# A change to a kernel

A Trainium2 kernel in Tile. Each change is traced through the code before it is run; then its result is given, and at the end why.

## The inputs

From the reference program:

~~~python
D_MODEL = 2048
BATCH = 1
SEQ = 256
DEPTH = 1
HEAD_DIM = 128
ATTN_GROUPS = ((128, 1), (512, 4), (2048, 16))
N_GROUPS = 3
ATTN_HEADS_PER_GROUP = 8
ATTN_QKV_WIDTH = N_GROUPS * ATTN_HEADS_PER_GROUP * HEAD_DIM
ATTN_OUT_WIDTH = ATTN_HEADS_PER_GROUP * HEAD_DIM
HGRN_HEADS = 8
HGRN_KEY_DIM = 128
HGRN_VAL_DIM = 128
HGRN_WIDTH = HGRN_HEADS * HGRN_KEY_DIM
HGRN_CHUNK = 64
ROPE_THETA = 10000.0
NORM_EPS = 1e-6
D_FF = -(-8 * D_MODEL // (3 * 256)) * 256
IN_COLS = 3 * ATTN_QKV_WIDTH + 4 * HGRN_WIDTH + 2 * D_MODEL
kernel_name = "hybrid_dilated_attn_hgrn2_gated_block"
_drawn_inputs = setup_inputs
def setup_inputs(seed: int = 0) -> dict:
    key = jax.random.key(seed)
    ks = jax.random.split(key, 16)
    f32 = jnp.float32
    def w(k, shape, fan_in):
        return jax.random.normal(k, shape, f32) * (fan_in ** -0.5)
    def gain(k, shape):
        return 1.0 + 0.02 * jax.random.normal(k, shape, f32)
    return {
        "x": jax.random.normal(ks[0], (BATCH, SEQ, D_MODEL), f32),
        "w_in": w(ks[1], (DEPTH, D_MODEL, IN_COLS), D_MODEL),
        "w_attn_branch": w(ks[2], (DEPTH, ATTN_OUT_WIDTH, D_MODEL), ATTN_OUT_WIDTH),
        "w_hgrn_branch": w(ks[3], (DEPTH, HGRN_HEADS * HGRN_VAL_DIM, D_MODEL), HGRN_HEADS * HGRN_VAL_DIM),
        "w_mix_out": w(ks[4], (DEPTH, D_MODEL, D_MODEL), D_MODEL),
        "hgrn_lower_bounds": 0.1 * jax.random.normal(ks[5], (DEPTH + 1, HGRN_WIDTH), f32),
        "hgrn_norm_gain": gain(ks[6], (DEPTH, HGRN_HEADS * HGRN_VAL_DIM)),
        "norm_mix_pre": gain(ks[7], (DEPTH, D_MODEL)),
        "norm_mix_post": gain(ks[8], (DEPTH, D_MODEL)),
        "w_ffn_gate_up": w(ks[9], (DEPTH, D_MODEL, 2 * D_FF), D_MODEL),
        "w_ffn_down": w(ks[10], (DEPTH, D_FF, D_MODEL), D_FF),
        "norm_ffn_pre": gain(ks[11], (DEPTH, D_MODEL)),
        "norm_ffn_post": gain(ks[12], (DEPTH, D_MODEL)),
    }
def setup_inputs(seed=0):
    import zlib
    import numpy as np
    out = dict(_drawn_inputs(seed))
    spreads = {}
    factors = {'hgrn_lower_bounds': 5.505,
     'hgrn_norm_gain': 3.56,
     'norm_mix_post': 3.467,
     'norm_ffn_pre': 3.494,
     'norm_ffn_post': 5.042}
    for name, (base, spread) in spreads.items():
        noise = np.random.default_rng([zlib.crc32(name.encode()), seed]).standard_normal(out[name].shape)
        drawn = base * np.exp(spread * noise) if base else spread * noise
        out[name] = __import__('jax').numpy.asarray(drawn.astype(out[name].dtype))
    for name, factor in factors.items():
        out[name] = (out[name] * factor).astype(out[name].dtype)
    return out
~~~

## The kernel

This version passes the check below. Parts that the changes do not touch are left out, as marked.

~~~python
from collections import deque
from contextlib import ExitStack
from itertools import product
import numpy as np
import concourse.bacc as bacc
import concourse.bass as bass
import concourse.tile as tile
from concourse import mybir
from concourse._compat import with_exitstack
from concourse.bass_utils import run_bass_kernel_spmd
from concourse.masks import make_identity
F32 = mybir.dt.float32
# ... lines 13 to 17 left out
P = 128
S = 256
D = 2048
KD = D // P
# ... lines 22 to 28 left out
COL_Q, COL_K, COL_V = 0, 3072, 6144
COL_QR, COL_FR, COL_IR, COL_GR = 9216, 10240, 11264, 12288
COL_GA, COL_GB = 13312, 15360
H7 = (0, 1, 2)
PLAIN = [(m, 0) for m in range(KD // 2)]
GATE_UP = [(3, 0), (4, 0), (0, 1), (5, 0), (1, 1), (6, 0), (2, 1), (7, 0)]
FOUR = [(4, 0), (0, 1), (5, 0), (1, 1), (6, 0), (2, 1), (3, 1), (7, 0)]
MIX = [
    [(2, 0), (3, 0), (4, 0), (0, 1), (5, 0), (6, 0), (1, 1), (7, 0)],
    [(2, 0), (3, 0), (0, 1), (4, 0), (1, 1), (5, 0), (6, 0), (7, 0)],
]
GATE_UP3 = [(3, 0), (4, 0), (0, 2), (5, 0), (1, 1), (6, 0), (2, 2), (7, 0)]
# ... lines 41 to 47 stand in the diff
        self.kind, self.w, self.nk, self.col = kind, w, nk, col
        self.xs, self.evac = xs, evac
        self.pre, self.mid, self.post = pre, mid, post
        self.per = 4 if kind == "W" else 2
        self.width = 1024 // self.per
        self.steps = nk // self.per
        self.banks = None
class Wide:
    def __init__(self, w, cols, order, xs, seven, evac, flip, prep=None, pre=None, mid=None,
                 turn=None, halves=False):
        self.w, self.cols, self.order, self.xs, self.seven = w, cols, order, xs, seven
        self.evac, self.flip, self.prep, self.pre, self.mid = evac, flip, prep, pre, mid
        self.turn, self.halves, self.post = turn, halves, None
        self.last7 = max((i for i, (m, s) in enumerate(order) if s), default=None)
        self.bank, self.open, self.rest = {}, set(), None
# ... lines 63 to 71 left out
def tile_hybrid_block(ctx: ExitStack, tc: tile.TileContext, t, out):
    nc = tc.nc
    PSUM = bass.MemoryType.PSUM
    cpool = ctx.enter_context(tc.tile_pool(name="cpool", bufs=1, reuse_waits="tile"))
    stream = ctx.enter_context(tc.tile_pool(name="stream", bufs=1, reuse_waits="tile"))
    rpool = ctx.enter_context(tc.tile_pool(name="rpool", bufs=1, reuse_waits="tile"))
    hpool = ctx.enter_context(tc.tile_pool(name="hpool", bufs=1, reuse_waits="tile"))
    accp = ctx.enter_context(tc.tile_pool(name="accp", bufs=4, space=PSUM))
    auxp = ctx.enter_context(tc.tile_pool(name="auxp", bufs=4, space=PSUM))
    ctx.enter_context(tc.manual_schedule())
    serial = [0]
    def nm(s):
        serial[0] += 1
        return f"{s}_{serial[0]}"
    def rslot(s):
        return rpool.tile([P, 1024], F32R, tag="r", bufs=16, name=nm(s))
    def hslot(s):
        return hpool.tile([P, 2, 512], F32, tag="h", bufs=4, name=nm(s))
# ... lines 90 to 93 left out
    def p3(s, dtype, n, bufs, tag=None):
        return wide_pool[-1].tile([P, n], dtype, tag=tag or s, bufs=bufs, name=nm(s))
    def small(s, n=8, bufs=6):
        return cpool.tile([P, n], F32, tag=f"small{n}", bufs=bufs, name=nm(s))
    def mm(ps, lhsT, rhs, start, stop):
        nc.tensor.matmul(ps, lhsT, rhs, start=start, stop=stop, skip_group_check=True)
# ... lines 100 to 103 left out
        nc.scalar.activation(y, ss, AF.Ln, scale=1.0 / n, bias=bias[0])
        nc.scalar.activation(y, y, AF.Exp, scale=-0.5)
# ... lines 106 to 131 left out
    colg = cpool.tile([P, 48], F32, name="colg")
    r1c = cpool.tile([P, 2], F32, name="r1c")
# ... lines 134 to 138 left out
    dram = ctx.enter_context(
        tc.tile_pool(name="dram", bufs=1, space=bass.MemoryType.DRAM, reuse_waits="tile")
    )
    ph1 = ExitStack()
    kp = ph1.enter_context(tc.tile_pool(name="kp", bufs=1, reuse_waits="tile"))
    amask = kp.tile([P, 2, 512], F32, name="amask")
# ... lines 145 to 148 left out
    ph0 = ExitStack()
    wide_pool = [ph0.enter_context(tc.tile_pool(name="p0", bufs=1, reuse_waits="tile"))]
    cs = wide_pool[0].tile([P, 2, S], F32, name="cs")
    gainr = []
    fp = []
    def fslot(s):
        return fp[0].tile([P, 1024], F32, tag="f", bufs=N_F, name=nm(s))
    def ptile(s):
        pool, n = (wide_pool[-1], 2) if wide_pool else (fp[0], 5)
        return pool.tile([P, 512], F32, tag="p", bufs=n, name=nm(s))
    def end_phase0():
        flush(evacs)
        ph0.close()
        wide_pool.pop()
        fp.append(ph1.enter_context(tc.tile_pool(name="fp", bufs=1, reuse_waits="tile")))
        attnT.append(Split("attnT", 8))
        recT.append(Split("recT", 8))
    blocks, chunks, wides, steps = [], [], [], []
    items_pre = {}
    items, slots, loaded = [], [], [0]
    def add(*args, **kw):
        b = Block(*args, **kw)
        blocks.append(b)
        for c in range(b.steps):
            j = len(chunks)
            if c % 2 == 0:
# ... lines 175 to 191 stand in the diff
        wides.append(b)
        for i in range(len(b.order)):
            n = len(steps)
            slots.append(lambda n=n: load_wide(n))
            items.append((steps, n, len(slots) - 1))
            steps.append([b, i, None, None])
# ... lines 198 to 201 left out
    def raw_slot():
        return stream.tile([P, 2048], F32, tag="raw", bufs=N_RAW, name=nm("raw"))
    def load_pair(j):
        raw = raw_slot()
        for i in range(2):
            b, c = chunks[j + i][:2]
            dst = chunks[j + i][2] = raw[:, i * 1024 : (i + 1) * 1024]
            rows = b.per * P
            src = b.w[c * rows : (c + 1) * rows, b.col : b.col + b.width]
            nc.sync.dma_start(
                dst.rearrange("p (k c) -> p k c", k=b.per),
                src.rearrange("(k p) c -> p k c", p=P),
            )
    def load_wide(n, pieces=None):
# ... lines 216 to 219 left out
        raw = steps[n][2]
        if by7 == 2:
            pieces = ((0, (1,)), (1, (0, 1)))
            nc.sync.dma_start(raw[:, :512], pre[n][:, :512])
        for g, ks in pieces or ((0, (0, 1)), (1, (0, 1))):
            at = g * 1024 + ks[0] * 512
            src = b.w[
# ... lines 227 to 232 left out
    pre, pre_in = {}, {}
    def weight_sums(jobs):
        def pieces(n):
            b, i = steps[n][:2]
            m = b.order[i][0]
            return [
                b.w[(2 * m + k) * P : (2 * m + k + 1) * P, b.cols[g] : b.cols[g] + 512]
                for g, k in product(range(2), repeat=2)
            ]
        def copy(n, lo):
            if lo == 0:
                pre[n] = dram.tile([P, 2048], F32, name=nm("presum"))
            r = pieces(n)
            for at, q in ((1, 0), (2, 0), (0, 1), (3, 3))[lo : lo + 2]:
                nc.gpsimd.dma_start(pre[n][:, at * 512 : (at + 1) * 512], r[q])
        def add(n, to, src):
            nc.gpsimd.dma_start(pre[n][:, to * 512 : (to + 1) * 512], src, accum_op=OP.add)
        stages = (
            (lambda n: copy(n, 0), lambda n: copy(n, 2)),
            (lambda n: add(n, 1, pieces(n)[1]), lambda n: add(n, 2, pieces(n)[2])),
            (lambda n: add(n, 0, pre[n][:, 1024:1536]),),
            (lambda n: add(n, 3, pre[n][:, :512]),),
        )
        for at in range(len(jobs) + 3):
            for lag in (3, 2, 1, 0):
                for part in stages[lag]:
                    if 0 <= at - lag < len(jobs):
                        part(jobs[at - lag])
                    yield
            yield
            yield
    def weight_sums_beside(jobs, slot):
        for n in jobs:
            x = [slot("pre") for _ in range(2)]
            b, i = steps[n][:2]
            m = b.order[i][0]
            r = [x[g][:, c * 512 : (c + 1) * 512] for g, c in ((0, 1), (0, 0), (1, 0), (1, 1))]
            for q, (g, k) in enumerate(product(range(2), repeat=2)):
                rows = slice((2 * m + k) * P, (2 * m + k + 1) * P)
                nc.gpsimd.dma_start(r[q], b.w[rows, b.cols[g] : b.cols[g] + 512])
            for _ in range(4):
                yield
            for at, (to, by) in enumerate(((2, 0), (0, 1), (1, 2), (3, 1))):
                nc.vector.tensor_add(r[to], r[to], r[by])
                if at % 2:
                    yield
            pre[n] = dram.tile([P, 2048], F32, name=nm("presum"))
            for g in range(2):
                nc.gpsimd.dma_start(pre[n][:, g * 1024 : (g + 1) * 1024], x[g])
            for _ in range(3):
                yield
# ... lines 284 to 289 left out
    def ahead_of_time(i):
        kind, n = items[i][:2]
# ... lines 292 to 298 left out
    def split(i):
        if i < len(items):
            kind, n = items[i][:2]
            (split_wide if kind is steps else split_chunk)(n)
# ... lines 303 to 307 left out
    def multiply(i):
        kind, n = items[i][:2]
# ... lines 310 to 322 left out
        return stream.tile([P, 2048], F32R, tag="w", bufs=N_SPLIT, name=nm("w"))
    def split_chunk(j):
        raw, w = chunks[j][2], wslot()
# ... lines 326 to 329 left out
        b, i, raw = steps[n][:3]
# ... lines 331 to 336 left out
    def multiply_chunk(j, sides=(0, 1)):
        b, c = chunks[j][:2]
        wh, wl = (w.rearrange("p (k c) -> p k c", k=b.per) for w in chunks[j][3:])
        if b.banks is None:
            b.banks = [acc_bank() for _ in range(2)]
        for s in sides:
            if s == 1 and c == 0 and b.mid:
                b.mid()
            for kk in range(b.per):
                k = b.per * c + kk
                first, last = k == 0, k == b.nk - 1
                xh, xl, both = b.xs(k)
# ... lines 349 to 356 left out
                pair = [(b.banks[s], h, both), (b.banks[s][:, :S], l, xh)]
# ... lines 358 to 360 left out
        b, i, raw = steps[n][:3]
# ... lines 362 to 402 left out
    def sum_slot():
        return p3("sum", F32, 1536, 3 if fp else 1)
    def multiply_wide(n, sides=(0, 1), groups=(0, 1), between=lambda: None):
        b, i = steps[n][:2]
        m, by7 = b.order[i]
        def bank(key, side):
            if key not in b.bank:
                b.bank[key] = acc_bank() if b.flip != (side == 1) else aux()
            return b.bank[key]
        def prod(key, x, w, j, last=False):
            ps = bank(key, 0 if type(key) is tuple else 1)
            wh, wl = (v[:, j * 512 : (j + 1) * 512] for v in w)
            mm(ps, x[0], wh, key not in b.open, False)
            mm(ps, x[0], wl, False, False)
            mm(ps, x[1], wh, False, last)
            b.open.add(key)
        def act_of(s, k):
            return [x[:, s * P : (s + 1) * P] for x in b.xs(2 * m + k)[:2]]
        w = steps[n][3]
        if not by7:
            if n == 0:
                for g, k, s in product(range(2), repeat=3):
                    prod((s, g), act_of(s, k), w, 2 * g + k)
                between()
                return
            for s in sides:
                for g in groups:
                    for k in range(2):
                        prod((s, g), act_of(s, k), w, 2 * g + k, i == len(b.order) - 1 and k == 1)
                if s == 0:
# ... lines 433 to 436 left out
        prod((0, 1), act_of(0, 1), t, 3)
        prod("p1", act_of(0, 0), t, 2, last)
        prod((0, 0), sums(3), t, 1)
        prod("p6", sums(1), t, 0, last)
        between()
        prod("p5", sums(0), d, 1, last)
        prod("p7", sums(2), d, 0, last)
        prod((1, 1), act_of(1, 1), d, 2)
    def gather_first(b):
# ... lines 446 to 448 left out
        e, x = b.rest, b.bank
# ... lines 450 to 452 left out
    def gather_second():
# ... lines 454 to 457 left out
        e, x = b.rest, b.bank
# ... lines 459 to 462 left out
    def complete(b, key):
        add_to = nc.vector.tensor_add if key[1] else nc.vector.tensor_sub
        add_to(b.rest[key], b.bank[key], b.rest[key])
# ... lines 466 to 481 left out
    def pair_sums(src, out, slot, pairs=H7):
# ... lines 483 to 495 left out
    class Split:
        def __init__(self, s, nk, slot=rslot):
# ... lines 498 to 500 left out
        def __call__(self, k):
            x = self.slots[k // 2]
            both = self.flat[k // 2][:, k % 2 * 512 : k % 2 * 512 + 512]
# ... lines 504 to 532 left out
    def transpose_in(src, gcol, dst, c, apart=False):
        ps = []
        for k in (2 * c, 2 * c + 1):
            if apart or not ps:
                bank = aux()
            ps.append(bank[:, :S] if apart else bank[:, (k % 2) * S : (k % 2 + 1) * S])
            for b in range(2):
                nc.tensor.transpose(
                    ps[-1][:, b * P : (b + 1) * P],
                    src[k // 4][:, b, (k % 4) * P : (k % 4 + 1) * P],
                    ident,
                )
        def high(kk):
            k = 2 * c + kk
            nc.scalar.activation(dst(k)[0], ps[kk], AF.Copy, scale=gcol[:, k : k + 1])
        def low(kk):
            k = 2 * c + kk
            nc.vector.scalar_tensor_tensor(
                out=dst(k)[1], in0=ps[kk], scalar=gcol[:, k : k + 1],
                in1=dst.f32(k), op0=OP.mult, op1=OP.subtract,
            )
        if apart:
            return high, low
        high(0), high(1), low(0), low(1)
# ... lines 557 to 570 left out
    evacs, turns, lanes, queue = deque(), deque(), [deque(), deque()], deque()
    back, beside, turned, hold, gathers = deque(), [deque() for _ in BESIDE], deque(), [False], []
# ... lines 573 to 580 left out
    def flush(q):
        while q:
            advance(q)
# ... lines 584 to 590 left out
    def flush_lanes():
        while queue or any(lanes):
            advance_lanes()
    xt = [hslot("x") for _ in range(4)]
    xv = t["x"][0].rearrange("(b p) c -> p b c", p=P)
    xT = Split("xT", KD)
# ... lines 597 to 623 left out
        for _ in range(24):
# ... lines 625 to 630 left out
    def bounds():
        for _ in range(2):
# ... lines 633 to 636 left out
        nc.vector.tensor_copy(colg[:, 16:48], ps[:, 16:48])
        l0, l1 = colg[:, 32:40], colg[:, 40:48]
# ... lines 639 to 649 left out
        nc.vector.tensor_scalar(lb1, lb, -1.0, 1.0, op0=OP.mult, op1=OP.add)
        ready.add("lb")
    def keep_warm(n):
        ps = aux()
        for _ in range(n):
            mm(ps, warm[:, :P], warm, True, True)
    def start():
        keep_warm(WARM)
        ps = aux()
        nc.tensor.transpose(ps[:, :16], rowg[:16], ident[:16, :16])
        nc.vector.tensor_copy(colg[:, :16], ps[:, :16])
        high, low = transpose_in(xt, colg, xT, 0, True)
        for kk in range(2):
            high(kk)
            low(kk)
            split_first(0, kk)
        keep_warm(BRIDGE)
        transpose_in(xt, colg, xT, 1)
        split_first(0, 2)
        split_first(0, 3)
        lanes[0].append(opening())
        lanes[1].append(bounds())
    def more_x(c):
        if 0 < c < KD // 2 - 1:
            transpose_in(xt, colg, xT, c + 1)
        if c == 2:
            lanes[1].append(pair_sums(xT, x7, lambda: rslot("so"), range(4)))
    fT, staysT, movesT, gN, iN = {}, {}, {}, {}, {}
    def turned_inputs():
        planes = {}
        for half, name in product(range(2), "fq"):
            planes[name, half] = rslot("planes").bitcast(U16)
            for z in range(2):
                c = slice(z * 512, (z + 1) * 512)
                nc.sync.dma_start_transpose(
                    planes[name, half][:, z * 1024 : (z + 1) * 1024].rearrange("p (n t) -> p n t", n=4),
                    waits[name, half][:, c],
# ... lines 687 to 693 left out
        def join(copy, half, z, to, c, plane):
            copy(
                to.bitcast(U16).rearrange("p (h t z) -> p z h t", h=4, z=2)[:, z],
                plane[:, z * 1024 : (z + 1) * 1024]
                .rearrange("p (h c t) -> p c h t", h=4, c=2)[:, c],
            )
        while not fp:
            yield
        for half in range(2):
            f, stays, moves = fT[half], staysT[half], movesT[half] = [fslot(n) for n in ("f", "st", "mv")]
            for z in range(2):
                for c in range(2):
                    join(nc.scalar.copy, half, z, f[:, c * 512 : (c + 1) * 512], c, planes["f", half])
                for c, to in enumerate((stays, moves)):
                    join(nc.vector.tensor_copy, half, z, to[:, 512:], c, planes["q", half])
                yield
            by_head = f.rearrange("p (c h t) -> p h c t", c=2, h=4)
            for h in range(4):
                g = 4 * half + h
                nc.vector.tensor_scalar(
                    by_head[:, h], by_head[:, h], lb1[:, g : g + 1], lb[:, g : g + 1],
                    op0=OP.mult, op1=OP.add,
                )
            lanes[0].append(recurrence(half))
            for _ in range(11):
                yield
        nc.sync.dma_start(amask, t["amask"])
    def totals(b, then):
        while "r1c" not in ready:
            yield
        keys = ((0, 0), (0, 1), (1, 0), (1, 1))
        if b.rest:
            for key in keys:
                complete(b, key)
            yield
        for key in keys:
            then(key, b.rest[key] if b.rest else b.bank[key])
# ... lines 731 to 733 left out
    def stored(names, func):
        def ev(b):
            def then(key, src):
                s, g = key
                e = b.rest[key]
                nc.scalar.activation(e, src, func, scale=r1c[:, s : s + 1])
                if names[g] not in waits:
                    waits[names[g]] = dram.tile([S, 512], F32, name=nm("waits"))
                nc.scalar.dma_start(waits[names[g]][s * P : (s + 1) * P, :], e)
            return totals(b, then)
        return ev
    def planes_stored(names, func, then_table=None):
        def ev(b):
            while "r1c" not in ready:
                yield
            for key in ((0, 0), (0, 1), (1, 0), (1, 1)):
                complete(b, key)
            for s, g in product(range(2), repeat=2):
                yield
                e, flat = b.rest[s, g], (ptile("flat") if s else amask[:, g, :]).bitcast(U16)
                nc.scalar.activation(e, e, func, scale=r1c[:, s : s + 1])
                nc.scalar.activation(
                    flat.rearrange("p (z c) -> p z c", z=2),
                    e.bitcast(U16).rearrange("p (c z) -> p z c", z=2), AF.Copy,
                )
                if names[g] not in waits:
                    waits[names[g]] = dram.tile([S, 1024], U16, name=nm("waits"))
                nc.scalar.dma_start(waits[names[g]][s * P : (s + 1) * P, :], flat)
            yield
            if then_table:
                nc.scalar.preload_act_table_set(then_table)
        return ev
    def evac_i(b):
        def then(key, src):
            s, g = key
            if s == 0:
                iN[g] = hslot("v")
            nc.scalar.activation(iN[g][:, s, :], src, AF.Copy, scale=r1c[:, s : s + 1])
        return totals(b, then)
    def evac_g(b):
        def then(key, src):
            s, g = key
            if s == 0:
                gN[g] = hslot("g")
            d = gN[g][:, s, :]
            nc.scalar.activation(d, src, AF.Silu, scale=r1c[:, s : s + 1])
            nc.vector.tensor_mul(d, d, gainr[0][:, g * 512 : (g + 1) * 512])
        return totals(b, then)
    def nslot(s):
        return fslot(s).rearrange("p (b c) -> p b c", b=2)
    def fetch(dst, key, rows, **sizes):
        nc.sync.dma_start(dst, waits[key].rearrange(rows, **sizes))
    def fetch_values(half):
        for g in range(3):
            vN[half, g] = nslot("v")
            fetch(vN[half, g], ("v", g, half), "(j two) c -> j two c", two=2)
    def fetch_gate(key, slot):
        def go():
            gates[key] = slot("gate")
# ... lines 793 to 804 stand in the diff
                nc.scalar.activation(w[o : o + 64], src[n : n + 64], AF.Copy)
            yield
            u = src
            nc.vector.tensor_mul(u, src, by_rows(cos, 2))
            nc.vector.tensor_mul(w, w, by_rows(sin, 2))
# ... lines 810 to 832 stand in the diff
                        mm(ps[:, P * (g + 1) : P * (g + 2)], q[:, h, own], k[:, h, own], True, True)
            yield
            ps, ms = [], []
            for par in range(2):
                p, m = ptile("p"), small("m")
                nc.vector.tensor_tensor_reduce(
                    out=p, in0=scores[par], in1=amask[:, par, :], scale=1.0, scalar=3e38,
                    op0=OP.add, op1=OP.min, accum_out=m[:, 0:1],
                )
                nc.scalar.activation(p, p, AF.Exp, scale=-1.0, bias=m[:, 0:1], accum_out=m[:, 1:2])
# ... lines 843 to 850 left out
            banks = [aux(), aux()]
            for c, (par, p) in product(range(4), enumerate(ps)):
                at = c % 2 * S + par * P
                nc.tensor.transpose(
                    banks[c // 2][:, at : at + P], p[:, c * P : (c + 1) * P], ident
                )
            yield
            for p, bank in zip(ps, banks):
                nc.scalar.activation(p, bank, AF.Copy)
            yield
            o = aux()
            for c in range(2):
                mm(o[:, :S], vN[half, 0][:, c, hs], ps[0][:, c * S : (c + 1) * S], c == 0, False)
            for c, par in product(range(2, 4), range(2)):
# ... lines 865 to 875 stand in the diff
        ov = o[:, :S].rearrange("p (two j) -> p two j", two=2)
        def high():
            nc.scalar.activation(hi.rearrange("p (j two) -> p two j", two=2), ov, AF.Copy)
        def low():
            nc.vector.tensor_sub(
                lo.rearrange("p (j two) -> p two j", two=2), ov,
                attnT[0].f32(k).rearrange("p (j two) -> p two j", two=2),
            )
        return [high, low]
    def recurrence(half):
        f, stays, moves, g = fT[half], staysT[half], movesT[half], gN[half]
# ... lines 887 to 897 left out
        at, ends = (fslot(n) for n in ("at", "end"))
        hl = fp[0].tile([P, 1024], F32R, tag="f", bufs=N_F, name=nm("hl"))
        hl = [(hl[:, :512], hl[:, 512:])]
        nc.gpsimd.memset(at, 0.0)
        hold[0] = True
        if half == 0:
            nc.vector.tensor_copy(onesr, ones)
        for c in range(2):
            nc.vector.tensor_scalar(keys[c], chunk(f, c), -1.0, 1.0, op0=OP.mult, op1=OP.add)
        used, end = 0, f
        def high(c, n):
            nc.scalar.activation(hl[c][0], ends[:, n * 512 : (n + 1) * 512], AF.Copy)
        def low(c, n):
            nc.vector.tensor_sub(
                hl[c][1], ends[:, n * 512 : (n + 1) * 512], hl[c][0].bitcast(F32)
            )
        def added(c):
            ps = aux()
            for n in range(2):
                mm(ps, onesr, hl[c][n], n == 0, n == 1)
# ... lines 918 to 922 left out
                ps.rearrange("p (e t) -> p e t", e=4),
            )
        yield
        for c in range(2):
            nc.vector.tensor_mul(chunk(ends, c), queries[c], keys[c])
        high(0, 0)
        yield
        hl.append([fp[0].tile([P, 512], F32R, tag="p", bufs=5, name=nm("hl")) for _ in range(2)])
        low(0, 0)
        high(1, 1)
        yield
        for c in range(2):
            nc.vector.tensor_mul(queries[c], queries[c], chunk(f, c))
        low(1, 1)
        yield
# ... lines 938 to 952 left out
        for lev, w in enumerate((*LEVELS, 64)):
# ... lines 954 to 957 left out
            for h in range(4) if w > 1 else ():
                mm(
# ... lines 960 to 968 left out
            for x, l, r, c in ((keys[1], slice(0, w), 1, 1), (queries[0], slice(w, 2 * w), 0, 0)):
# ... lines 970 to 1003 left out
        for h in range(4):
            hs = slice(h * P, (h + 1) * P)
            mm(ps[:, hs], keys[0][:, hs], queries[1][:, hs], True, True)
        for h in range(4):
            hs = slice(h * P, (h + 1) * P)
# ... lines 1009 to 1016 left out
        for h in range(4):
            hs = slice(h * P, (h + 1) * P)
            mm(o[0][:, hs], a0[:, hs], v[:, 0, hs], True, True)
            mm(o[1][:, hs], a2[:, hs], v[:, 0, hs], True, False)
            mm(o[1][:, hs], at[:, 512 + h * P : 512 + (h + 1) * P], v[:, 1, hs], False, True)
        yield
        ss, rr = small("ss"), small("rr")
        for i in range(2):
            junk = ptile("junk")
            for h in range(4):
                hs = slice(h * P, (h + 1) * P)
                nc.scalar.activation(
                    junk[:, hs], o[i][:, hs], AF.Square,
# ... lines 1030 to 1034 left out
        rt = fslot("rt").rearrange("p (b c) -> p b c", b=2)
        for i in range(2):
            for h in range(4):
                hs = slice(h * P, (h + 1) * P)
                nc.vector.scalar_tensor_tensor(
                    out=rt[:, i, hs], in0=o[i][:, hs], scalar=rr[:, 4 * i + h : 4 * i + h + 1],
                    in1=g[:, i, hs], op0=OP.mult, op1=OP.mult,
# ... lines 1042 to 1044 left out
        for j in range(2):
            ps = aux()
            for h in range(2):
                for i in range(2):
                    hs = slice((2 * j + h) * P, (2 * j + h + 1) * P)
                    nc.tensor.transpose(
                        ps[:, h * S + i * P : h * S + (i + 1) * P], rt[:, i, hs], ident
                    )
            recT[0].put(2 * half + j, ps.rearrange("p (h t) -> p h t", h=2))
# ... lines 1054 to 1068 stand in the diff
        def go(banks):
            part[j] = rslot("part").bitcast(F32).rearrange("p (b c) -> p b c", b=2)
            for i in range(2):
                nc.vector.tensor_mul(part[j][:, i, :], banks[i], gates["r", j][:, i, :])
                yield
        return go
    def evac_attn_branch(j):
        def go(banks):
            if not yT:
                yT.append(Split("yT", KD))
            y = gates["a", j]
            for i in range(2):
                nc.vector.tensor_mul(y[:, i, :], banks[i], y[:, i, :])
                nc.vector.tensor_add(y[:, i, :], y[:, i, :], part[j][:, i, :])
                yield
            turns.append(yT[0].turned(y, 2 * j, 2))
        return go
    zg, hx, gpost, zss = {}, {}, [], []
    h_t, hT = {}, []
    def begin_mix():
        flush(evacs)
        nc.scalar.preload_act_table_set("natural_log_exp_and_others")
        zss.append(small("zss"))
        for j in range(2):
            gpost.append(rslot("gpost").bitcast(F32))
# ... lines 1094 to 1097 left out
        for j in range(4):
            hx[j] = rslot("hx").bitcast(F32).rearrange("p (b c) -> p b c", b=2)
# ... lines 1100 to 1134 left out
    def turn_side(m, s):
# ... lines 1136 to 1142 left out
        for kk in range(2):
            k = 2 * m + kk
            nc.scalar.activation(
                hT[0](k)[0][:, t], ps[:, kk * P : (kk + 1) * P], AF.Copy,
                scale=colg[:, 16 + k : 17 + k],
# ... lines 1148 to 1212 left out
    def more_h(c):
# ... lines 1214 to 1220 left out
        if c == 4:
            lanes[1].append(pair_sums(hT[0], h7, lambda: rslot("so"), range(5)))
    def second_norm():
# ... lines 1224 to 1236 left out
        ready.add("r2")
    def end_phase1():
        ph1.close()
        p3 = ctx.enter_context(tc.tile_pool(name="p3", bufs=1, reuse_waits="tile"))
        wide_pool.append(p3)
    act_t, h7 = [], {}
    def turn_act(u):
# ... lines 1244 to 1248 left out
            )
        for s in range(2):
            for z in range(2):
                nc.sync.dma_start_transpose(
                    turned[z].bitcast(U16).rearrange("p (k t) -> p k t", k=4)[:, :, s * P : (s + 1) * P],
                    flat[s].bitcast(U16)[:, z * 512 : (z + 1) * 512],
                )
        yield
        yield
        x = rslot("act").bitcast(F32)
        words = x.bitcast(U16).rearrange("p (n z) -> p z n", z=2)
        for z in range(2):
            nc.scalar.activation(words[:, z, :], turned[z].bitcast(U16), AF.Copy)
        act_t.append(dram.tile([P, 1024], F32, name=nm("acts")))
        nc.scalar.dma_start(act_t[-1], x)
    act_in, prepared = [], [0]
    def fetch_act(upto):
        while len(act_in) <= min(upto, 2 * len(act_t) - 1, KF // 2 - 1):
            x = rslot("act").bitcast(F32)
# ... lines 1268 to 1270 left out
    def evac_first(b):
# ... lines 1272 to 1275 left out
        for s in range(2):
            nc.scalar.activation(g[s], b.bank[s, 0], AF.Silu, scale=r2c[:, s : s + 1])
        yield
        for s in range(2):
            nc.vector.tensor_mul(u[s], b.bank[s, 1], g[s])
        turns.append((g, u))
    def evac_ffn(b):
        e = b.rest
        for key in ((0, 0), (0, 1), (1, 0), (1, 1)):
            complete(b, key)
            s, g = key
            if g == 0:
                nc.scalar.activation(e[key], e[key], AF.Silu, scale=r2c[:, s : s + 1])
# ... lines 1289 to 1341 left out
    def so_far_of(ss, i):
        b = small("base")
        nc.vector.tensor_reduce(
            b[:, 0:1], ss[:, 4 * i : 4 * i + 3], op=OP.add, axis=mybir.AxisListType.X
        )
        nc.vector.tensor_scalar(b[:, 0:1], b[:, 0:1], 1.0 / D, EPS, op0=OP.mult, op1=OP.add)
# ... lines 1348 to 1350 left out
    def finish(i, j):
# ... lines 1352 to 1359 left out
        def store(j, lo=0, hi=512, eng=nc.sync):
            z = fz[j][:, i, lo:hi]
            nc.vector.scalar_tensor_tensor(
                out=z, in0=z, scalar=r3, in1=h_t[j][:, i, lo:hi], op0=OP.mult, op1=OP.add
            )
            eng.dma_start(out[0, i * P : (i + 1) * P, j * 512 + lo : j * 512 + hi], z)
        rsqrt_mean(r3, sq, D, bases[i])
        store(0, 0, 128)
        store(0, 128, 512, nc.scalar)
        store(1)
# ... lines 1370 to 1378 stand in the diff
            advance_lanes()
    def begin_wides():
        flush(lanes[0])
        flush(evacs)
        while 1 not in h7:
            advance(lanes[1])
    def more_y(c):
        if c == 3:
            lanes[1].append(y_sums())
    def y_sums():
# ... lines 1389 to 1397 stand in the diff
    early = [
        ("g", "g", COL_GR, 512),
        (("q", 0), ("q", 1), COL_QR, 512),
        (("f", 0), ("f", 1), COL_FR, 512),
# ... lines 1402 to 1407 stand in the diff
    for n, (k0, k1, col, step) in enumerate(early):
        ev = {
            "i": evac_i, "g": evac_g,
# ... lines 1411 to 1438 stand in the diff
                       lambda k: yT[0].after(turns)(k), lambda m: y7[m], evac_mix, j == 0,
                       pre=begin_mix if j == 0 else None)
        if j == 0:
            wides[-1].post = lambda c: flush(turns) if c == 1 else None
# ... lines 1443 to 1445 left out
    add_wide_block(w, (0, FF), PLAIN, lambda k: hT[0](k), None, evac_first, True, mid=more_h)
    spare = wides[-1], 0
    for j in range(1, 11):
        add_wide_block(w, (512 * j, FF + 512 * j), (GATE_UP4 if j > 1 else GATE_UP3) if j < 3 else GATE_UP5, lambda k: hT[0](k),
                       lambda m: h7[m], evac_ffn, j % 2 == 0,
                       pre=begin_wides if j == 1 else None, turn=1)
    for j in range(2):
        add_wide_block(t["w_ffn_down"][0], (1024 * j, 1024 * j + 512), DOWN[j], act,
                       lambda m: a7[m], evac_down, j % 2 == 1, prep=prep_act,
                       pre=begin_down if j == 0 else None, turn=3 if j == 0 else None)
    wides[len(early) - 1].pre = lambda: turned.append(turned_inputs())
    wides[-3].post = lambda c: fetch_act(c // 2) if c in (1, 3) else None
    kept = [n for n, (b, i, *_) in enumerate(steps) if b.order[i][1] == 2]
    back.append(weight_sums(kept[:10]))
    for n, q in enumerate(beside):
        slot = fslot if n > 1 else lambda s: rslot(s).bitcast(F32)
        q.append(weight_sums_beside(kept[10 + 5 * n : 15 + 5 * n], slot))
    load_x(0, 0, 256)
    load_wide(0, ((0, (0,)), (0, (1,))))
    load_x(0, 256, 512)
    load_wide(0, ((1, (0,)), (1, (1,))))
    loaded[0] = 1
    for j in range(1, 4):
        if j < 3:
            load_upto(j)
        load_x(j)
    start()
    split(1)
    load_upto(AHEAD + N_RAW - 1)
    for i in range(len(items)):
        kind, n, _ = items[i]
        b, c = kind[n][:2]
        wide = kind is steps
        if wide:
            now[0] = b
        if c == 0 and b.pre:
            b.pre()
        if not wide and n in items_pre:
            items_pre[n]()
        if together <= i < together + 5:
            if i == together:
                flush(evacs)
# ... lines 1488 to 1495 left out
        if b.post:
            b.post(c)
        advance(evacs)
        if wide and c == b.turn:
            flush(evacs)
            turned.append(turn_act(turns.popleft()))
        advance(turned)
        for _ in range(2):
# ... lines 1504 to 1508 left out
        if c == (len(b.order) if wide else b.steps) - 1:
            evacs.append(b.evac(b if wide else b.banks))
            if wide:
                advance(evacs)
# ... lines 1513 to 1529 left out
def _tables():
# ... lines 1531 to 1536 left out
    amask = np.full((P, 2, 512), 1e30, np.float32)
# ... lines 1538 to 1550 left out
def kernel(**inputs):
# ... lines 1552 to 1558 left out
    for name, a in arrays.items():
        args[name] = nc.dram_tensor(
# ... lines 1561 to 1567 left out
~~~

## The check

Each version is built for the chip and then run in the instruction-level simulator with its race detector on. The run must end, and the outputs must be finite and agree with the reference within bounds. A version can fail by a data race, a semaphore race, a deadlock, NaN or inf, wrong values, a read of memory that it has not written, or a refusal by the build. The simulator fills memory that was never written with NaN and refuses most reads of bytes that still belong to an earlier tile. Tile gives a tile its slot at its first write; tiles of one tag take their slots in the order in which the code first writes them, while other ready work may be reordered; a deadlock over slots is found when the kernel is built.

## Change 1, to the kernel above

~~~diff
--- before.py
+++ after.py
@@ -41,7 +41,7 @@
 GATE_UP4 = [(4, 0), (5, 0), (0, 2), (6, 0), (1, 1), (2, 2), (3, 1), (7, 0)]
 GATE_UP5 = [(5, 0), (6, 0), (0, 2), (2, 2), (1, 1), (4, 2), (3, 1), (7, 0)]
 DOWN = [[(m, m in by7) for m in range(KF // 2)] for by7 in (range(4, 20, 3), (2, 4, 7, 10, 13, 16, 18))]
-ADDING, QUIET, BESIDE = 44, 9, (118, 122, 166, 181)
+ADDING, QUIET, FETCH, BESIDE = 36, 10, 12, (127, 131, 166, 181)
 N_F, N_RAW, N_SPLIT, AHEAD, WARM, BRIDGE = 17, 3, 3, 2, 8, 6
 class Block:
     def __init__(self, kind, w, nk, col, xs, evac, pre=None, mid=None, post=None):
@@ -175,17 +175,14 @@
                 slots.append(lambda j=j: load_pair(j))
             items.append((chunks, j, len(slots) - 1))
             chunks.append([b, c, None, None, None])
-    def add_wide(w, nk, col, xs, ev, post=None):
-        for i in range(2):
-            add("W", w, nk, col + 256 * i, xs, both_halves(ev, i), post=post if i == 0 else None)
-    def both_halves(ev, i):
+    def both_halves(ev):
         def go(banks):
             s = ptile("sum").rearrange("p (h t) -> p h t", h=2)
             for n, ps in enumerate(banks):
                 nc.scalar.activation(s[:, n, :], ps[:, S:], AF.Copy)
             for n, ps in enumerate(banks):
                 nc.vector.tensor_add(s[:, n, :], ps[:, :S], s[:, n, :])
-            yield from ev(i, s)
+            yield from ev(s)
         return go
     def add_wide_block(*args, **kw):
         b = Wide(*args, **kw)
@@ -793,12 +790,13 @@
             fetch(gates[key], key, "(b p) c -> p b c", p=P)
         return go
     qkT, vN = {}, {}
-    def evac_rope(key, tab, then=None):
+    def evac_rope(kind, pair, g, tab, then=None):
         cos = tabs[:, tab, :]
         sin = tabs[:, tab + 1, :]
-        def ev(i, src):
-            if i == 0:
-                qkT[key] = fslot("qk").rearrange("p (h t) -> p h t", h=4)
+        def ev(src):
+            if kind == "q":
+                both = fslot("qk").rearrange("p (z h t) -> p z h t", z=2, h=2)
+                qkT["q", pair, g], qkT["k", pair, g] = both[:, 0], both[:, 1]
             yield
             w = ptile("w").rearrange("p (h t) -> p h t", h=2)
             for o, n in ((0, 64), (64, 0)):
@@ -810,23 +808,24 @@
             if not then:
                 yield
             nc.vector.tensor_add(
-                qkT[key][:, 2 * i : 2 * i + 2, :].rearrange("p h (two j) -> p h two j", two=2),
+                qkT[kind, pair, g].rearrange("p h (two j) -> p h two j", two=2),
                 u.rearrange("p h (j two) -> p h two j", two=2),
                 w.rearrange("p h (j two) -> p h two j", two=2),
             )
-            if i == 1 and then:
+            if then:
                 then()
         return ev
-    attnT, recT, heads = [], [], ([], [])
+    attnT, recT = [], []
     def attention():
         while queue:
-            half, h = queue.popleft()
-            hs = slice(h * P, (h + 1) * P)
+            pair, h = queue.popleft()
+            half, head = pair // 2, 2 * pair + h
+            hs = slice(head % 4 * P, (head % 4 + 1) * P)
             scores = [aux(), aux()]
             for par, ps in enumerate(scores):
                 own = slice(par * P, (par + 1) * P)
                 for g in range(3):
-                    q, k = qkT["q", half, g], qkT["k", half, g]
+                    q, k = qkT["q", pair, g], qkT["k", pair, g]
                     if g == 0:
                         mm(ps[:, :S], q[:, h, own], k[:, h, :], True, True)
                     else:
@@ -865,11 +864,10 @@
                 at = c % 2 * S + par * P
                 mm(o[:, par * P : (par + 1) * P], vN[half, c - 1][:, par, hs],
                    ps[1][:, at : at + P], False, c == 3)
-            heads[half].append(h)
-            if half == 0 and len(heads[0]) == 4:
+            if head == 3:
                 fetch_values(1)
             yield
-            for part in attended(4 * half + h, o):
+            for part in attended(head, o):
                 part()
     def attended(k, o):
         hi, lo, _ = attnT[0](k)
@@ -1054,15 +1052,6 @@
             yield
         ready.add(("rec", half))
     gates = {}
-    def evac_gate(key):
-        def go(banks):
-            d = gates[key] = hslot("gate")
-            for i in range(2):
-                nc.scalar.activation(
-                    d[:, i, :], banks[i], AF.Sigmoid, scale=r1c[:, i : i + 1]
-                )
-                yield
-        return go
     yT = []
     part = {}
     def evac_rec_branch(j):
@@ -1370,9 +1359,9 @@
         store(2, eng=nc.scalar)
         store(3)
     w_in = t["w_in"][0]
-    def start_attention(half):
+    def start_attention(pair):
         def go():
-            queue.extend((half, h) for h in range(4))
+            queue.extend((pair, h) for h in range(2))
         return go
     def begin_branches():
         while ("rec", 1) not in ready:
@@ -1389,9 +1378,10 @@
         while not {0, 1} <= yT[0].there:
             yield
         yield from pair_sums(yT[0], y7, lambda: rslot("so"), (0, 1))
-    def make_room(c):
+    def last_heads(c):
         if c == 2:
-            flush(evacs)
+            flush_lanes()
+        if c == 3:
             for q in beside:
                 flush(q)
             end_phase1()
@@ -1402,6 +1392,7 @@
         (("r", 0), ("r", 1), COL_GB, 512),
         (("r", 2), ("r", 3), COL_GB + 1024, 512),
         (("a", 0), ("a", 1), COL_GA, 512),
+        (("a", 2), ("a", 3), COL_GA + 1024, 512),
     ]
     early += [(("v", g, 0), ("v", g, 1), COL_V + 1024 * g, 512) for g in range(3)]
     early += [("i", "i", COL_IR, 512)]
@@ -1411,28 +1402,25 @@
             "q": planes_stored((k0, k1), AF.Silu, "sigmoid_and_others"),
             "f": planes_stored((k0, k1), AF.Sigmoid),
         }.get(k0[0]) or stored((k0, k1), AF.Copy if k0[0] == "v" else AF.Sigmoid)
-        add_wide_block(w_in, (col, col + step), FOUR if n in (4, 6, 8) else GATE_UP if n else PLAIN, xT,
+        add_wide_block(w_in, (col, col + step), FOUR if n in (4, 6, 9) else GATE_UP if n else PLAIN, xT,
                        lambda m: x7[m], ev, n % 2 == 0, mid=more_x if n == 0 else None, halves=n == 0)
-    for half in range(2):
-        for g in range(3):
-            c = 1024 * g + 512 * half
-            add_wide(w_in, KD, COL_Q + c, xT, evac_rope(("q", half, g), 0),
-                     post=(lambda c: end_phase0() if c == 2 else None) if half == g == 0 else None)
-            if g == 2 and half == 0:
-                items_pre[len(chunks)] = lambda: fetch_values(0)
-            add_wide(w_in, KD, COL_K + c, xT, evac_rope(("k", half, g), 2,
-                     start_attention(half) if g == 2 else None))
-    for j in range(6):
+    for pair, g in product(range(4), range(3)):
+        c = 1024 * g + 256 * pair
+        if (pair, g) == (0, 2):
+            items_pre[len(chunks)] = lambda: fetch_values(0)
+        add("W", w_in, KD, COL_Q + c, xT, both_halves(evac_rope("q", pair, g, 0)),
+            post=(lambda c: end_phase0() if c == 2 else None) if pair == g == 0 else None)
+        add("W", w_in, KD, COL_K + c, xT, both_halves(
+            evac_rope("k", pair, g, 2, start_attention(pair) if g == 2 else None)))
+    for j in range(8):
         key, slot = (("r", j), nslot) if j < 4 else (("a", j - 4), hslot)
-        items_pre[len(chunks) + 12 + 2 * j] = fetch_gate(key, slot)
-    for j in range(2, 4):
-        add("N", w_in, KD, COL_GA + 512 * j, xT, evac_gate(("a", j)))
+        items_pre[len(chunks) - FETCH + 2 * j] = fetch_gate(key, slot)
     for j in range(4):
         add("N", t["w_hgrn_branch"][0], 8, 512 * j, lambda k: recT[0](k), evac_rec_branch(j),
             pre=begin_branches if j == 0 else None)
     for j in range(4):
         add("N", t["w_attn_branch"][0], 8, 512 * j, lambda k: attnT[0](k), evac_attn_branch(j),
-            pre=flush_lanes if j == 0 else None, post={0: make_room, 1: more_y}.get(j))
+            post={0: last_heads, 1: more_y}.get(j))
     for j in range(2):
         last_mix = len(wides)
         add_wide_block(t["w_mix_out"][0], (1024 * j, 1024 * j + 512), MIX[j],
~~~

### Trace

1. The diff in order:
   - Constants: `ADDING` 44 to 36, `QUIET` 9 to 10, new `FETCH = 12`, and `BESIDE` starts at 127, 131 instead of 118, 122.
   - `add_wide` is removed. `both_halves(ev)` handles one 256-column block; tag "p" of `ptile`.
   - `evac_rope` puts q and k of one head pair in one "f" tile.
   - `attention` indexes by pair, and `heads` goes.
   - `evac_gate` is removed. Gates a2, a3 go through DRAM `waits` and tag "h".
   - `start_attention` queues two heads.
   - `make_room` becomes `last_heads`; the `flush_lanes` before the attention branch moves.
   - `early` gains a block (11 now), and `FOUR` indices become 4, 6, 9.
   - The q/k blocks are added by pair; gate fetches move to `len(chunks) - FETCH + 2*j`.

2. Shapes of the shared tile. `fslot("qk")` is [P,1024]; `"p (z h t) -> p z h t", z=2, h=2` gives t=256. `both[:, 0]` is [P,2,256]. The add writes `qkT[kind, pair, g]` as p h two j from `u` and `w`, each [P,2,256]. The shapes match.

3. Could k look up its tile before q made it? The key is set when `kind == "q"`. The q block is added first, and its evac enters the `evacs` FIFO four chunks before k's. For (0,0), q sets both keys; for (3,2), likewise. The name exists before k's add.

4. Head numbers. Pair 0 gives heads 0, 1; pair 1 gives 2, 3; pair 3 gives 6, 7. `half = pair // 2`, `hs = head % 4`: head 5 has half 1 and columns 128:256 of `vN[1, g]`. Weight column `1024*g + 256*pair` for pair 2 is 512, which is head 4 of the group. Scores use `q[:, h, own]` with h in 0..1, inside the tile. `then()` runs after the k add of g=2, so all six planes of the pair have been written.

5. Values. `fetch_values(0)` is in `items_pre` at chunk 16, before q of (0,2). Its source `waits[("v", g, 0)]` comes from early blocks 7 to 9; block 10 (eight items) and sixteen chunks follow, with an evac advance per item. The pool `fp` exists since `end_phase0` at c==2 of the first block. `fetch_values(1)` is issued at `head == 3`, after that head's last `vN[0]` product.

6. "f" slots, 17. A half formerly held six q/k tiles; now each pair holds three, so six per half again. Near chunk 24: recurrence up to six inputs plus `at`, `end`, `hl` and `rt` in part, values 3, q/k 3, at most about 16. Near chunk 48: q/k at most 6 and values 3, as in the old half with fewer left waiting, since pair 0's tiles retire earlier. Gates r0 to r3 arrive at chunks 84, 86, 88, 90: gates 4, values 3, q/k at most 6 make 13, leaving 4 for the rest of `recurrence(1)`. If that recurrence still held seven there, the slot would be wanted before its release. Lane pacing is in left-out lines, so this stays open but unproved.

7. "h" slots, 4. After x they hold `gN[0]`, `gN[1]`, `iN[0]`, `iN[1]`. Fetches of a0, a1 fall at chunks 92, 94, and a2, a3 at 96, 98. At 96 `b.pre()` (`begin_branches`, waiting on `("rec", 1)`) runs before `items_pre`, so a2 and a3 come after both recurrences. a0 and a1 need only the two tiles of half 0, whose recurrence is first in `lanes[0]` and has over 80 chunks to end. The order suffices on the printed lines.

8. Gates a2, a3 content. The early block at `COL_GA + 1024` with step 512 covers gate columns 1024 and 1536, the columns the old N blocks read. `.get("a")` is None, so `stored` with `AF.Sigmoid` and scale `r1c` applies; `fetch` reads `"(b p) c -> p b c"` into [P,2,512]. a3 is loaded at chunk 98, and `evac_attn_branch(3)` runs after chunk 127. Its bytes come from its own name.

9. PSUM bank change. Block 10 has `n % 2 == 0`, so flip is True: its totals sit in the four `accp` banks, where the last early block used `auxp` before. The next chunk block needs two `acc_bank()`s. Would they be wanted before the totals are read? After the last item `evacs.append(...)` and `advance(evacs)` run in the same trip; `totals` performs `complete` on all four keys before its first yield. The reads precede the first chunk matmul in program order, so the banks can be released.

10. Removed flush before the attention branch. N blocks have per=2: c=0 reads heads 0, 1; c=1 heads 2, 3; c=2 heads 4, 5; c=3 heads 6, 7. `last_heads` flushes lanes in post of c==2, before chunk c=3 is multiplied. Heads 4, 5 were queued near chunk 72 and are read at chunk 114; about seven yields each fit well within 42 items. Splits ahead touch weights only. The late heads are covered by the flush.

11. `flush(evacs)` was dropped before `end_phase1`. Which evac still reads `fp`? `evac_rec_branch(3)` reads `gates["r", 3]`. It is appended after chunk 111, and the advances after attention c=0, 1, 2 execute i=0, i=1 and its end. Post at c==3 comes fourth. No `fp` read is left when `ph1.close()` runs. Attention `ptile`s also end with the lane flush at c==2.

12. "r" slots, 16, with the first two `beside` generators using `rslot`. xT keeps 8, the two generators take 2 each, and `recT`/`attnT` add slots as written. Relative to the first q chunk, `BESIDE` starts at 39 and 43 (38 and 42 before); nine yields per job, five jobs, ends near 84 and 88. The third attnT slot (head 4) is now written soon after 72, where the old half 1 started at 96. 8 + 4 + 3 plus two or more recT slots exceeds 16 if the overlap is real. `advance` pacing is left out, so the overlap cannot be settled; the shortage would show as a slot deadlock in the build.

13. Step counts. `kept` comes from `order` entries with s == 2: 2 + 2 + 8*3 = 28, unchanged and indexed by new step numbers automatically. Item totals go from 224 to 216 before mix, and the `BESIDE` numbers were moved accordingly.

14. Weighing. Data, indices, banks and gate sources close. The riskiest new access is the attention-branch product reading attnT without a prior flush, closed by `if c == 2: flush_lanes()` and by the early queueing of heads 4, 5. What remains is slot pressure in tags "r" and "f", which would appear as a deadlock at build. The forecast is a pass, with that deadlock as the main alternative.

Verdict before the run: it passes the check (chance of passing: 69 in 100).

### Result

The version deadlocked.

~~~text
DeadlockException: Deadlock detected!
Tile a2_900_6342 (needed by I-6345, InstActivation from kernel.py::1011) is waiting for a slot of tag 'p' of pool 'fp' (bufs=5); all of that tag's slots are held by a0_901_6343, p_883_6255, p_885_6259, sum_893_6296, w_899_6339.
Tile raw_903_6350 (needed by I-6351, InstDMACopy from kernel.py::208) is waiting for a slot of tag 'raw' of pool 'stream' (bufs=3); all of that tag's slots are held by raw_870_6137, raw_879_6201, raw_890_6275.
If the tiles on a line above must be live at the same time, raise bufs= for their tag or give some of them another tag.
  line 1552, in kernel: with tile.TileContext(nc) as tc:
~~~

## Trying a fix

The message's first line says that `a2_900` finds all five slots of tag "p" in `fp` held: `p_883` and `p_885` by a head in `attention`, `sum_893` and `w_899` by one `evac_rope`, and `a0_901` by the recurrence. Each pair lives across `yield`s, so a0 and a2 beside them make 2 + 2 + 2 = 6. The raw wait is likely a follower. `start_attention(pair) if g == 2` set it off: six blocks of four chunks queue the first heads at chunk 24, where a half formerly needed 48, and the third pair's soon after 72, where the old half 1 started near 96, these likely during a recurrence. The repair must lower the peak to five. A sixth buffer costs 2 KiB where the printed pools already total 210 KiB. `w` has the size of its destination, `qkT[kind, pair, g]`, so the rotated copy can be built there, already in its final order.

~~~diff
--- before.py
+++ after.py
@@ -799,11 +799,14 @@
                 qkT["q", pair, g], qkT["k", pair, g] = both[:, 0], both[:, 1]
             yield
-            w = ptile("w").rearrange("p (h t) -> p h t", h=2)
+            w = qkT[kind, pair, g].rearrange("p h (two j) -> p h two j", two=2)
+            turn = src.rearrange("p h (j two) -> p h two j", two=2)
+            sin2 = sin.rearrange("p (j two) -> p two j", two=2)
             for o, n in ((0, 64), (64, 0)):
-                nc.scalar.activation(w[o : o + 64], src[n : n + 64], AF.Copy)
+                nc.scalar.activation(w[o : o + 64], turn[n : n + 64], AF.Copy)
             yield
             u = src
             nc.vector.tensor_mul(u, src, by_rows(cos, 2))
-            nc.vector.tensor_mul(w, w, by_rows(sin, 2))
+            for h in range(2):
+                nc.vector.tensor_mul(w[:, h], w[:, h], sin2)
             if not then:
                 yield
@@ -811,5 +814,5 @@
                 qkT[kind, pair, g].rearrange("p h (two j) -> p h two j", two=2),
                 u.rearrange("p h (j two) -> p h two j", two=2),
-                w.rearrange("p h (j two) -> p h two j", two=2),
+                w,
             )
             if then:
~~~

Attention holds two "p" tiles, a rope evacuation one and the recurrence two, which makes five. The final add reads and writes the same elements in one order, so the in-place form keeps the values. The "f" tile of q is first written a step or two earlier, which adds slight pressure on its 17 slots. The main danger is a second shortage, of "f" near the gate fetches or of "r" near the third attention pair, which this deadlock could have hidden. Chance of passing: 66 in 100.

The patched version produced NaN or inf.

~~~text
NonfiniteError: amask_105 has 150 nan elements, 0.2288818359375%
~~~

### A second try, on top of the first

The build now gets through: the slot deadlock is gone, and a fault that it hid shows. The 150 NaNs of `amask_105` are 0.2289% of 65536 elements, the size of one `amask[:, par, :]`. `planes_stored` uses `amask` as scratch for U16 halves, and the mask itself is loaded only at the end of `turned_inputs`. That generator goes on at chunk 2, when `fp` appears, and yields 2 + 11 times per half, so the load falls at chunk 28. `evac_rope` for k of (0, 2) calls `then()` at chunk 26, so `attention` likely reads leftover planes first. `start_attention(pair)` set this off, as half 0 formerly needed 48 chunks. The load must precede pair 0. Directly after `while not fp` it follows `flush(evacs)`, so every plane has been stored.

~~~diff
--- before.py
+++ after.py
@@ -697,4 +697,5 @@
         while not fp:
             yield
+        nc.sync.dma_start(amask, t["amask"])
         for half in range(2):
             f, stays, moves = fT[half], staysT[half], movesT[half] = [fslot(n) for n in ("f", "st", "mv")]
@@ -715,5 +716,4 @@
             for _ in range(11):
                 yield
-        nc.sync.dma_start(amask, t["amask"])
     def totals(b, then):
         while "r1c" not in ready:
~~~

The mask load now comes near chunk 2 in program order, more than twenty chunks before the first score reads it, and Tile makes it wait for the stores that read the planes. No slot is taken or released differently, so the build should still find no deadlock. The remaining risks are a left-out use of `amask` as scratch between the two load points, and another value or race fault later in the run that the early stop hid. Chance of passing: 86 in 100.

The patched version passed the check.

The pass shows that the mask load before the first heads removes the NaNs. The patched version was not run on a chip. Together the patches cure the fault and keep the pair order. They give up a little room: the "f" tile of q is claimed two steps earlier. "must lower the peak to five" was not shown. "queue the first heads at chunk 24" should be 26, as the second try counts. The recurrence's overlap and the lane pacing rest on left-out lines.

## Why change 1 failed

Two rules decide the case. For slots: the tiles of one tag that are live together, over all generators that draw on it, may not exceed `bufs`. Before the change the three users did not meet in this way. The earlier heads of the third pair are the likely reason.

For scratch: a tile lent as scratch holds the borrower's bytes until the code writes it again. Tile orders a read and a write of the same bytes as the code lists them, so a read listed before the reload gets the old bytes, with no race to report. `planes_stored` borrows `amask` through `amask[:, g, :]`, and `tensor_tensor_reduce` reads it as the mask. On the printed lines nothing tied that read to the load: no name in `ready` stands for the mask, and only the distance in chunks kept them in order. U16 halves read as F32 can be NaN, and leftovers that were finite would have given wrong values without one. The deadlock hid this, because the build ended before anything ran.

On a chip. The build stops while the instructions are being ordered, so no program exists and nothing reaches a chip.

The trace in hindsight. No step counted tag "p". Step 1 named it, but step 6 summed "f", step 7 "h" and step 12 "r", and step 11 touched "p" only for the end of the pool. Step 14 then confined the pressure to "tags "r" and "f"". The kind of failure was listed as the main alternative, under the wrong tags, and neither of those two showed a shortage in the patched version, which passed.

Steps 6 and 10 already placed events near chunks 24, 48 and 72. Setting the tiles of attention, q/k evacuation and recurrence side by side would have shown the exposure, though the exact trip depends on pacing in left-out lines.

No step asked what else attention reads on its new date. Step 5 did so for the values, and step 8 for the gates. The same question about `amask` leads to its one printed load at the end of `turned_inputs`, whose yields can be counted on the printed lines. So step 14 is wrong that the data "close".

Two more statements are wrong, though they did not decide the case. Step 13 says that "the `BESIDE` numbers were moved accordingly", but 166 and 181 stayed, and the first two rose by nine where the early blocks gained eight items. Step 6 leaves out that the last two `beside` generators take their slots through `fslot`, two "f" tiles each. If `BESIDE` counts items, as step 12 takes it, the first of them starts at chunk 78, before the gate fetches, so "leaving 4" is too many.

To carry over. When a change moves a generator in time against the others, do two things. Add up the live tiles of every tag it shares with the generators it now overlaps, small scratch tags included, and compare the sum with `bufs`. Then list everything it reads and check that each load still stands before the first read of it, above all for a tile that was lent as scratch.
